# A change to a kernel

A Trainium2 kernel in raw Bass. Each change is traced through the code before it is run; then its result is given, and at the end why.

## The inputs

From the reference program:

~~~python
D_MODEL = 1024
BATCH = 1
SEQ = 256
DEPTH = 1
DEC_BATCH = 8
DEC_SEQ = 1
PAST_LEN = 1024
PAGE_SIZE = 128
POOL_WINDOWS = (2, 4, 8, 16)
N_POOL_GROUPS = len(POOL_WINDOWS)
POOL_GROUP_DIM = D_MODEL // 8
D_POOL = N_POOL_GROUPS * POOL_GROUP_DIM
POOL_STATE_LEN = max(POOL_WINDOWS) - 1
HEAD_DIM = 64
N_HEADS = D_MODEL // 128
D_ATT = N_HEADS * HEAD_DIM
Q_BLOCK = 128
FORGET_BIAS_INIT = 3.0
N_BRANCHES = 2
D_IN = D_POOL + 3 * D_ATT + N_HEADS + N_BRANCHES * D_MODEL
N_EXPERT_GROUPS = 4
EXPERTS_PER_GROUP = 8
N_EXPERTS = N_EXPERT_GROUPS * EXPERTS_PER_GROUP
TOP_K_IN_GROUP = 2
D_EXPERT = D_MODEL // 2
RMS_EPS = 1e-6
kernel_name = 'hybrid_pool_fox_hmoe_step'
~~~

The reference program's inputs, by name, type and shape:

~~~text
x_prompt: float32 [1, 256, 1024]
x_sample: float32 [8, 1, 1024]
cache_k: float32 [1, 80, 128, 8, 64]
cache_v: float32 [1, 80, 128, 8, 64]
cache_logf: float32 [1, 80, 128, 8]
state_pool: float32 [1, 8, 15, 512]
page_table: int32 [8, 8]
norm_mix: float32 [1, 1024]
w_in: float32 [1, 1024, 4104]
b_forget: float32 [1, 8]
w_pool: float32 [1, 4, 128, 128]
pool_scale: float32 [1, 512]
w_up_pool: float32 [1, 512, 1024]
w_up_att: float32 [1, 512, 1024]
w_out: float32 [1, 1024, 1024]
norm_ffn: float32 [1, 1024]
w_router_group: float32 [1, 1024, 4]
b_router_group: float32 [1, 4]
w_router_expert: float32 [1, 4, 1024, 8]
b_router_expert: float32 [1, 4, 8]
w_gate: float32 [1, 32, 1024, 512]
w_up: float32 [1, 32, 1024, 512]
w_down: float32 [1, 32, 512, 1024]
norm_final: float32 [1024]
~~~

## The kernel

This version passes the check below. Parts that the changes do not touch are left out, as marked.

~~~python
import numpy as np
import concourse.bass as bass
from concourse import mybir
from contextlib import ExitStack
F32 = mybir.dt.float32
I32 = mybir.dt.int32
ALU = mybir.AluOpType
ACT = mybir.ActivationFunctionType
AX = mybir.AxisListType
P = 128
D = 1024
DK = D // P
SEQ = 256
PB = SEQ // P
NS = 8
TOK = SEQ + NS
TPAD = SEQ + 32
HEADS, HD = 8, 64
DC = HEADS * HD
CC = DC // P
PAGES = 8
# ... lines 22 to 24 left out
WINDOWS = (2, 4, 8, 16)
PLEN = 15
PAD = 16
F2 = 64 + 8
GROUPS, PER_GROUP = 4, 8
EXPERTS = GROUPS * PER_GROUP
FE = 512
FC = FE // P
EPS = 1e-6
QSCALE = HD ** -0.5
BIG = 1e30
C_U, C_Q, C_K, C_V = 0, 1, 2, 3
# ... lines 37 to 40 left out
CAP = 32
RANKS = 288
MAXOVER = 2 * TOK // CAP
QUART = D // 4
SROW = SEQ + 4 * CAP
SLOT = 4096
RING = 9
# ... lines 48 to 52 left out
def constants():
# ... lines 54 to 57 left out
    sum8 = np.zeros((P, F2))
# ... lines 59 to 69 left out
    late = {
# ... lines 71 to 74 left out
        "block": np.tile(np.arange(1, 9) * float(CAP), (P, 1)),
# ... lines 76 to 95 left out
def columns(parts):
    at, out = 0, {}
# ... lines 98 to 101 left out
def build(nc, t):
    early, late, poolc, _ = constants()
    (ce, ne), (cl, nl), (cp, np_), (cm, nm) = columns(early), columns(late), columns(poolc), columns(moe_constants())
    ctx = ExitStack()
    with ctx:
        def sb(name, shape, dt=F32):
            return ctx.enter_context(nc.sbuf_tensor(name, shape, dt))
        def sem(name):
            return ctx.enter_context(nc.semaphore(name))
        ring = sb("ring", [P, RING * SLOT + P])
        x9 = sb("x9", [P, SLOT])
        slot = [ring[:, n * SLOT:(n + 1) * SLOT] for n in range(RING)] + [x9[:]]
# ... lines 114 to 125 left out
        cpa = end8[:, 1952 + 2 * DC:1952 + 2 * DC + np_]
        C = {n: cpa[:, a:b].rearrange("p (g n) -> p g n", g=CC) for n, (a, b) in cp.items()}
# ... lines 128 to 136 stand in the diff
        E = {n: cea[:, a:b] for n, (a, b) in ce.items()}
        L = {n: cla[:, a:b] for n, (a, b) in cl.items()}
        ident = E["ident"]
        nmix = sb("nmix", [P, DK])
        nffn = sb("nffn", [P, DK])
        ones = sb("ones", [P, P])[:]
        wf = sb("wf", [P, DK, 32])
        blocks = sb("blocks", [P, 256])
        wr = sb("wr", [P, DK, EXPERTS + GROUPS])
        br = blocks[:, 0:EXPERTS + GROUPS]
# ... lines 147 to 153 left out
        part = sb("part", [P, DC])
        rootB = part[:, 0:TOK]
        stat = sb("stat", [P, 32])
# ... lines 157 to 163 stand in the diff
        NFRONT = 7150
        front = sb("front", [P, NFRONT])
        at = [0]
# ... lines 167 to 197 left out
        f_ln = mk[0:F2, 0:TOK]
        sums = carve(NS * HEADS).rearrange("p (b n) -> p b n", b=NS)
        dens, pnew = m1, scs[:, :, PAGES]
# ... lines 201 to 212 stand in the diff
        hE = carve(P).rearrange("p (c g s) -> p c g s", c=2, g=2)
        hLast = xg[:, 0:P].rearrange("p (c g s) -> p c g s", c=2, g=2)
# ... lines 215 to 231 left out
        lg = temp(3 * 36).rearrange("p (b n) -> p b n", b=3)
# ... lines 233 to 243 left out
        psum = ctx.enter_context(nc.psum_tensor("bank", [P, 8 * 512], F32))
        bank = [psum[:, i * 512:(i + 1) * 512] for i in range(8)]
# ... lines 246 to 251 stand in the diff
        taken = [sem(f"bank{i}_taken") for i in range(8)]
# ... lines 253 to 282 left out
        last_step, where, before = [-1] * FRONT, {}, {}
# ... lines 284 to 303 left out
        turn, fills, big = {}, [0] * 8, [0]
        def assign(b, *label):
            if b is None:
                b = (BIG0, BIG1)[big[0] % 2]
# ... lines 308 to 314 stand in the diff
                assign({CC * C_Q + 2: SCORES, CC * C_Q + 3: TR}.get(a), "proj", a // CC, a % CC)
# ... lines 316 to 339 left out
            elif step in ("scores", "pT"):
                for f in range(2):
                    assign((PAIR if step == "scores" else PAIRT)[f], step, a, f)
# ... lines 343 to 357 stand in the diff
            sem(n) for n in ("x_sample_in", "x_prompt_in", "early_consts_in", "late_consts_in", "norm_mix_in", "forget_weights_in",
                             "page_index_in", "pool_weights_in", "router_in", "norm_final_in", "page_forgets_in"))
        out_tok, out_pool, out_y = sem("prompt_rows_written"), sem("outputs_written_by_pool"), sem("y_written")
# ... lines 361 to 369 stand in the diff
        s_xTs, in_bf = sem("x_sample_transposed"), sem("forget_bias_in")
        s_sqd, s_xT, s_rB, s_rootB, s_hT, s_diag, s_pif, s_pi, s_zero = (sem(n) for n in (
            "second_block_squared", "x_transposed", "roots_spread", "roots_spread_copied", "hT_ready", "roots_on_diagonal",
            "page_numbers_ready", "page_numbers_spread", "windows_padded"))
        s_prod2, s_pooled, s_spool, l_pool = (sem(n) for n in (
# ... lines 375 to 380 left out
        s_rmax, s_exp, s_probs, s_merge = sem("row_max_ready"), sem("prompt_exp_ready"), sem("probs_ready"), sem("branches_merged")
        s_gsh, s_gex, s_tsh, s_tex = (sem(n) for n in ("group_logits_shifted", "group_exp_ready", "top_logits_shifted", "top_exp_ready"))
        s_rr, s_slots, s_lst, s_blk, s_wr = (sem(n) for n in (
# ... lines 384 to 405 left out
        ident8 = ident[0:NS, 0:NS]
        BLOCKS = ((2, NS), (0, P), (1, P))
        BLOCKS_AT = 6
        def count_full(*label):
            b, n = turn[label]
            return filled[b], n + 1
        def count_taken(*label):
            b, n = turn[label]
            return taken[b], n + 1
# ... lines 415 to 421 stand in the diff
            if item[0] == "V" and item[1] % 4 != 3:
                return s_vused, 3 * (item[1] // 4) + item[1] % 4 + 1
            return count_full(*last_use[item])
        def wait_loaded(eng, *item):
            eng.wait_ge((s_pages if item[0] in "KV" else s_slot)[where[item]], loaded[item])
            return slot[where[item]]
# ... lines 428 to 440 left out
        block = ctx.enter_context(nc.Block())
        @block.sync
        def _(sp):
# ... lines 444 to 465 left out
            for n, q in enumerate(FREED):
                if q < FRONT:
                    sp.wait_ge(*count_used([i for i in STREAM if where[i] == q][-1]))
                elif q == 6:
                    sp.wait_ge(*count_full("pv", CC - 1))
                    sp.wait_ge(out_tok, 16 * 3)
                elif q == 7:
                    sp.wait_ge(*count_full("merge", DK - 1))
                elif q == 8:
# ... lines 475 to 481 stand in the diff
                sp.wait_ge(s_gu if m < 2 else s_dn, e + 1)
# ... lines 483 to 520 left out
        def _(pool):
            g = nc.gpsimd
            links = [0]
            def link(ins):
                links[0] += 1
                ins.then_inc(l_pool, 1)
                pool.wait_ge(l_pool, links[0])
            for tile in (uP, winA, winB):
                ins = g.memset(tile[:, :, 0:PAD], 0.0)
# ... lines 530 to 591 left out
        def _(act):
# ... lines 593 to 599 left out
            def full(*label):
                act.wait_ge(*count_full(*label))
                return bank[turn[label][0]]
            links = [0]
            def link(ins):
                links[0] += 1
                ins.then_inc(l_act, 1)
                act.wait_ge(l_act, links[0])
            squared = [0]
            def mean_square(b, n, out):
                if squared[0]:
# ... lines 611 to 625 stand in the diff
            act.wait_ge(s_pad, 2)
            s.activation(warm, eps, ACT.Sqrt)
            for b, n in ((0, P), (2, NS)):
                act.wait_ge(*((in_xs, 16) if b == 2 else (in_xp, 16)))
                mean_square(b, n, sqout)
            act.wait_ge(s_sqd, 1)
# ... lines 632 to 637 stand in the diff
                act.dma_start(state[0:NS * PLEN, :], t["state_pool"][0].rearrange("b j n -> (b j) n")).then_inc(in_pool, 16)
# ... lines 639 to 641 left out
            def router_loads():
                act.dma_start(nffn[:], t["norm_ffn"][0].rearrange("(p k) -> p k", p=P)).then_inc(in_route, 16)
                for g in range(GROUPS):
                    act.dma_start(wr[:, :, g * PER_GROUP:(g + 1) * PER_GROUP], t["w_router_expert"][0, g].rearrange("(k p) e -> p k e", p=P)).then_inc(in_route, 16)
                act.dma_start(wr[:, :, EXPERTS:], t["w_router_group"][0].rearrange("(k p) g -> p k g", p=P)).then_inc(in_route, 16)
# ... lines 647 to 652 stand in the diff
                    scale = QSCALE if a == C_Q else 1.0
                    src = full("proj", a, n)
# ... lines 655 to 659 left out
                elif step == "nat":
                    if a in (C_Q, C_V):
                        rows = slice(0, NS if a == C_Q else 4 * NS)
# ... lines 663 to 720 left out
                elif step == "pv":
                    s.copy(attT[:, a, 0:SEQ], full("pv", a)[:, 0:SEQ]).then_inc(taken[TR], 1)
                elif step == "out":
                    act.wait_ge(s_merge, DK)
                    act.wait_ge(out_pool, 16 * 6)
# ... lines 726 to 755 stand in the diff
                    s.activation(warm, eps, ACT.Exp)
# ... lines 757 to 778 left out
            act.wait_ge(s_pad, 8)
            act.wait_ge(s_smp, n_later + EXPERTS)
            s.activation(sqend[:, 0:QUART], bank[SACC][:, 0:QUART], ACT.Square, scale=D ** -0.5, accum_out=rowsq[:, 2]).then_inc(s_sq, 1)
            act.wait_ge(s_comb, n_later + EXPERTS)
            for half in range(2):
# ... lines 784 to 794 stand in the diff
            for q in range(2, 4):
                act.dma_start(y_s[q], yq[q * CAP:q * CAP + NS]).then_inc(out_ys, 16)
        @block.vector
        def _(dve):
            v = nc.vector
            links = [0]
            def link(ins):
                links[0] += 1
                ins.then_inc(l_dve, 1)
                dve.wait_ge(l_dve, links[0])
            def full(*label):
                dve.wait_ge(*count_full(*label))
                return bank[turn[label][0]]
            v.memset(eps, EPS).then_inc(s_pad, 1)
            v.memset(rowsq[:], 1.0).then_inc(s_pad, 1)
            v.memset(ones, 1.0).then_inc(s_pad, 1)
# ... lines 811 to 817 stand in the diff
                dve.wait_ge(s_rt, count)
                link(v.tensor_scalar(a, a, EPS, -0.5, ALU.add, ALU.mult))
                link(v.reciprocal(r, r))
# ... lines 821 to 829 stand in the diff
            dve.wait_ge(in_ce, 16)
            v.tensor_scalar(ridx[:], bank[SUM][:, 0:NS], float(RUNS), E["row"], ALU.mult, ALU.add).then_inc(s_ridx, 1)
            dve.wait_ge(in_xp, 16)
            dve.wait_ge(s_pad, 2)
            v.scalar_tensor_tensor(sqout2, x[:, 1], 1.0 / D, x[:, 1], ALU.mult, ALU.mult, accum_out=rowsq[:, 1]).then_inc(s_sqd, 1)
# ... lines 835 to 837 left out
            for b, n in BLOCKS:
                ins = v.tensor_scalar(diag[0:n, b, 0:n], ident[0:n, 0:n], root[0:n, b], None, ALU.mult)
# ... lines 840 to 844 left out
            dve.wait_ge(s_rootB, 1)
            v.tensor_tensor(hT[:, :, SEQ:TOK], hT[:, :, SEQ:TOK], rootB[:, SEQ:TOK].unsqueeze(1).to_broadcast([P, DK, NS]), ALU.mult).then_inc(s_hT, 1)
            for k in range(DK):
# ... lines 848 to 856 stand in the diff
                        dve.wait_ge(in_bf, 16 * 2)
                        v.tensor_scalar(f_z, full("fsum")[0:F2, 0:TOK], bf[:, 0:1], None, ALU.add).then_inc(s_fz, 1)
                        dve.wait_ge(s_fz, 1)
                        v.tensor_scalar(f_min, f_z, 0.0, None, ALU.min).then_inc(taken[CHAIN], 1)
# ... lines 861 to 896 left out
                    elif step == "sprod":
                        dve.wait_ge(*count_taken("proj", C_K, CC - 1))
                        link(v.memset(prod, 0.0))
                        for f in range(2):
                            r = slice(HD * f, HD * f + HD)
                            ins = v.tensor_tensor(prod[r, f], sT[r, C_Q], sT[r, C_K], ALU.mult)
# ... lines 903 to 906 left out
                    elif step == "pool":
                        src = full("pool")
                        for n in range(CC):
                            ins = v.scalar_tensor_tensor(pooledT[:, n, SEQ:TOK], sT[:, C_U, n], 1.0 / WINDOWS[n] - 1.0, src[:, n * NS:(n + 1) * NS], ALU.mult, ALU.add)
# ... lines 911 to 930 left out
                    elif step == "dsums":
                        dve.wait_ge(s_pex, 1)
                        v.tensor_reduce(sums, pvals.rearrange("p b j h -> p b h j"), AX.X, ALU.add).then_inc(s_psm, 1)
                        for f in range(2):
                            r = slice(HD * f, HD * f + HD)
                            ins = v.tensor_tensor(prod[r, 0], sT[r, C_V], pnew.rearrange("p b (c f) -> p f c b", f=2)[r, f], ALU.mult)
                        link(ins)
                        link(v.tensor_tensor(dens, full("den")[:, 0:NS * HEADS].rearrange("p (b n) -> p b n", b=NS), pnew, ALU.add))
                        for f in range(2):
                            r = slice(HD * f, HD * f + HD)
                            ins = v.reciprocal(prod[r, 1], dens.rearrange("p b (c f) -> p f c b", f=2)[r, f])
# ... lines 942 to 945 left out
                        link(v.tensor_tensor(prod[:, 0, :, four], full("datt", a)[:, 0:4 * CC].rearrange("p (c b) -> p c b", c=CC), prod[:, 0, :, four], ALU.add))
# ... lines 947 to 967 left out
                    elif step == "up":
                        dve.wait_ge(*count_taken("gate", a))
                        v.scalar_tensor_tensor(gates[:, a], gates[:, a], 1.0, full("up", a)[:, 0:TOK], ALU.add, ALU.mult).then_inc(taken[turn["up", a][0]], 1)
                    elif step == "merge":
                        dve.wait_ge(*count_taken("gate", DK + a))
                        dve.wait_ge(*count_taken("up", a))
                        v.scalar_tensor_tensor(gates[:, DK + a], gates[:, DK + a], 1.0, full("merge", a)[:, 0:TOK], ALU.add, ALU.mult).then_inc(taken[turn["merge", a][0]], 1)
# ... lines 975 to 1014 stand in the diff
                link(v.tensor_reduce(top, values, AX.X, ALU.max))
# ... lines 1016 to 1025 left out
            def turned(n, first=False):
                dve.wait_ge(s_xt, n + 1)
                for c in range(2):
                    ins = v.tensor_tensor(xgT[:, c], bank[GATHER][:, c * P:(c + 1) * P].rearrange("p (g s) -> p g s", g=4),
                                          nq[:, c].unsqueeze(2).to_broadcast([P, 4, CAP]), ALU.mult)
                    if first and c == 0:
                        ins.then_inc(s_xgE, 1)
# ... lines 1033 to 1039 stand in the diff
                by_group = r_oh.unsqueeze(3).to_broadcast([P, 3, GROUPS, PER_GROUP])
                link(v.tensor_tensor(ra.rearrange("p b (g e) -> p b g e", g=GROUPS), lg[:, :, 0:EXPERTS].rearrange("p b (g e) -> p b g e", g=GROUPS), by_group, ALU.mult))
# ... lines 1042 to 1055 left out
                v.scalar_tensor_tensor(rankp, full("ranks")[:, 0:96].rearrange("p (b n) -> p b n", b=3), 1.0, rr, ALU.add, ALU.mult).then_inc(taken[BIG0], 1)
# ... lines 1057 to 1085 left out
                link(v.tensor_scalar(over, cs, L["part"], None, ALU.is_le))
# ... lines 1087 to 1102 left out
            def rows(n, i, b=TDOWN):
# ... lines 1104 to 1131 left out
            def later_block(r):
# ... lines 1133 to 1143 left out
                turned(r + EXPERTS)
                gate_up(r + EXPERTS)
# ... lines 1146 to 1152 stand in the diff
            dve.wait_ge(s_comb, n_later + EXPERTS)
            ysq = yst.rearrange("p b (q n) -> p q b n", q=4)
# ... lines 1155 to 1169 stand in the diff
            v.scalar_tensor_tensor(yq, bank[SACC][:, 0:QUART], root[:, 2], normq, ALU.mult, ALU.mult).then_inc(s_fin, 1)
        @block.tensor
        def _(pe):
            m = nc.tensor
            def free(*label):
                b, n = turn[label]
# ... lines 1176 to 1202 stand in the diff
                    for g in range(4):
                        last = m.matmul(bank[GATHER][CAP * g:CAP * (g + 1), 0:QUART], sel[0:n, i, b], h2[0:n, b, g * QUART:(g + 1) * QUART],
# ... lines 1205 to 1230 left out
            def combine(n, i):
# ... lines 1232 to 1237 left out
                for b in range(PB):
                    for g in range(4):
                        rows = slice(CAP * g, CAP * (g + 1))
                        last = m.matmul(acc[:, g, b], back[rows, i, b * P:(b + 1) * P], ysb[rows, i], start=False, stop=False, skip_group_check=True)
                last.then_inc(s_comb, 1)
            def keep_warm(b, n):
                m.matmul(bank[b][:, 0:n * P], ident, ident.unsqueeze(1).to_broadcast([P, n, P]), start=True, stop=True, skip_group_check=True)
# ... lines 1245 to 1273 left out
            pe.wait_ge(s_pad, 3)
            pe.wait_ge(s_diag, 1)
# ... lines 1276 to 1283 stand in the diff
                    a, n = a // CC, a % CC
                    if a == C_Q:
                        if n == 0:
                            w = wait_loaded(pe, "w", 1).rearrange("p (k n) -> p k n", k=DK // 2)
                            for c in range(CC):
                                out = free("proj", C_Q, c)
                                if c > 1:
                                    pe.wait_ge(s_hT, 2 * c + 3)
                                for k in range(4):
# ... lines 1293 to 1298 stand in the diff
                        for k in range(4, DK):
                            last = m.matmul(out[:, 0:TOK], w[:, k - 4, n * P:(n + 1) * P], hT[:, k, 0:TOK], start=False, stop=k == DK - 1)
                        last.then_inc(filled[turn["proj", C_Q, n][0]], 1)
# ... lines 1302 to 1310 left out
                elif step == "nat":
                    pe.wait_ge(*count_taken("proj", a, CC - 1))
                    if a in (C_Q, C_V):
                        out = free("natS", a)
                        for n in range(CC):
                            rows, src = (NS, sT[:, C_Q, n]) if a == C_Q else (4 * NS, sT_all[:, n])
# ... lines 1317 to 1438 left out
                elif step in ("up", "merge"):
# ... lines 1440 to 1443 left out
                    if a == 0 and step == "merge":
                        pe.wait_ge(*count_taken("datt", 1))
                        pe.wait_ge(*count_taken("pv", CC - 1))
                    src = mixedT if step == "up" else attT
                    for k in range(CC):
                        last = m.matmul(out[:, 0:TOK], w[:, k, a * P:(a + 1) * P], src[:, k], start=k == 0, stop=k == CC - 1)
# ... lines 1450 to 1500 stand in the diff
                    out = free("ranks")
                    pe.wait_ge(s_rr, 1)
                    m.matmul(out[:, 0:3 * EXPERTS], L["earlier"], rr.rearrange("p b n -> p (b n)"), start=True, stop=False, skip_group_check=True)
                    m.matmul(out[:, EXPERTS:3 * EXPERTS], ones, rr[:, 0].unsqueeze(1).to_broadcast([P, 2, EXPERTS]), start=False, stop=False, skip_group_check=True)
# ... lines 1505 to 1511 stand in the diff
                    keep_warm(PART, 2)
# ... lines 1513 to 1579 left out
            def later_block(r):
# ... lines 1581 to 1593 left out
                pe.wait_ge(s_slot[later_home[2]], 16 * r + (later_base[2] + 16))
# ... lines 1595 to 1601 stand in the diff
        "w_pool", "pool_scale", "w_up_pool", "w_up_att", "w_out", "norm_ffn", "w_router_group", "b_router_group",
# ... lines 1603 to 1621 left out
~~~

## The check

Each version is built for the chip and then run in the instruction-level simulator with its race detector on. The run must end, and the outputs must be finite and agree with the reference within bounds. A version can fail by a data race, a semaphore race, a deadlock, NaN or inf, wrong values, a read of memory that it has not written, or a refusal by the build. The simulator fills memory that was never written with NaN and refuses most reads of bytes that still belong to an earlier tile. The race detector takes semaphore waits and drains, with what follows from them, as order. Queue order serves between TensorE's matmuls and transposes, except in the row-tile case below; on another engine it does not order a compute instruction's write after an earlier compute instruction's read, whatever the distance. It also counts as data races, when nothing orders them, two engines on one PSUM bank and 32-partition quadrant, reads included; two matmuls from different row tiles of one tiling mode into one bank and quadrant; and two Pool instructions in which different Q7 cores both read or both write the same 16 partitions, the cores being counted from each operand's start partition. A wait on an engine's compute instruction covers its earlier compute instructions. Most reads of SBUF or PSUM bytes last written under another tensor's name are refused, padding included.

## Change 1, to the kernel above

~~~diff
--- before.py
+++ after.py
@@ -128,9 +128,11 @@
         lfT = end8[:, 3 * D + 96:3 * D + 608].rearrange("p (b i h) -> p b i h", b=NS, i=RLEN)
         lfC = end8[:, 3 * D + 608:3 * D + 1120].rearrange("p (b i h) -> p b i h", b=NS, i=RLEN)
         gates = end8[:, 0:NT * TOK].rearrange("p (n t) -> p n t", n=NT)
-        x = x9[:, 0:3 * D].rearrange("p (b n) -> p b n", b=3)
+        x = slot[6][:, 0:3 * D].rearrange("p (b n) -> p b n", b=3)
+        xT = x9[:, 0:DK * TPAD].rearrange("p (k n) -> p k n", k=DK)
         samp, unew = x9[:, 3 * D:3 * D + DC], x9[:, 3 * D + DC:4 * D]
-        sqmoe = x9[:, 3 * D:4 * D]
+        sqsum = x9[:, 3 * D:3 * D + TPAD]
+        sqc = x9[:, 3 * D + TPAD:3 * D + 3 * TPAD].rearrange("p (i n) -> p i n", i=2)
         hT = sb("hT", [P, DK, TPAD])
         cea = sb("cea", [P, ne])
         cla = sb("cla", [P, nl])
@@ -157,7 +159,7 @@
         hmax, hsum, hinv = (stat[:, i:i + 4].rearrange("p (f b) -> p f b", f=2) for i in (0, 4, 8))
         nmax = stat[0:NS * HEADS, 12:13]
         rs4 = stat[:, 16:20].rearrange("p (b h) -> p b h", b=PB)
-        eps, warm, halfsq, halfroot = stat[:, 20:21], stat[:, 21:22], stat[:, 22:24], stat[:, 24:25]
+        eps, warm = stat[:, 20:21], stat[:, 21:22]
         rowsq = sb("rowsq", [P, 3, 1])
         root = sb("root", [P, 3, 1])
         rowt = sb("rowt", [P, 3, 1])
@@ -201,12 +203,11 @@
         spread_p = front[:, 0:NS * PAGES * 32 + 24]
         pvals = front[:, 0:NS * PAGES * 32].rearrange("p (b j w) -> p b j w", b=NS, j=PAGES)[:, :, :, 24:]
         sqout = mixedT.rearrange("p c n -> p (c n)")[:, 0:D]
-        sqout2 = slot[6][:, 0:D]
+        sqout2 = x9[:, 3 * D:4 * D]
         h2 = carve(3 * D, 0).rearrange("p (b n) -> p b n", b=3)
         xg = carve(QUART)
         xgT = carve(QUART).rearrange("p (c g s) -> p c g s", c=2, g=4)
         sel = carve(2 * 3 * CAP).rearrange("p (i b n) -> p i b n", i=2, b=3)
-        xT1 = front[:, at[0]:at[0] + D].rearrange("p (k t) -> p k t", k=DK)
         back = carve(2 * SROW).rearrange("p (i n) -> p i n", i=2)
         gu = carve(QUART)
         sg = carve(P).rearrange("p (c g s) -> p c g s", c=2, g=2)
@@ -246,6 +247,7 @@
         BIG0, BIG1, PART, SUM, QB, CHAIN, SCORES, TR = range(8)
         PAIR, PAIRT = (SCORES, QB), (TR, SUM)
         XBANK = (BIG0, BIG1, SCORES, TR)
+        RAWX = (PART, SUM, QB, CHAIN)
         GATHER, GATEUP, TDOWN, SACC, ACC = BIG0, PART, SUM, BIG1, QB
         acc = psum[:, ACC * 512:(ACC + 4) * 512].rearrange("p (q b n) -> p q b n", q=4, b=2)
         filled = [sem(f"bank{i}_filled") for i in range(8)]
@@ -308,7 +310,6 @@
                 big[0] += 1
             turn[label] = (b, fills[b])
             fills[b] += 1
-        TPOSE = [(CHAIN, 2, range(DK)), (BIG0, 0, range(4)), (QB, 0, range(4, 8)), (BIG1, 1, range(4)), (SCORES, 1, range(4, 6)), (BIG0, 1, range(6, 8))]
         rows_of = (P, P, NS)
         for step, a in PLAN:
             if step == "proj":
@@ -343,15 +344,11 @@
             elif step == "pv":
                 assign(TR, "pv", a)
             elif step == "out":
-                for half in range(2):
-                    assign((PART, QB)[half], "opart", half), assign(SUM, "osum", half)
-                for i in range(4):
-                    assign((BIG0, BIG1, SCORES, TR)[i], "out", i)
-            elif step == "norm":
-                for i, (b, _, _) in enumerate(TPOSE):
-                    assign(b, "hT", i)
+                for c in range(DK):
+                    assign((BIG0, BIG1)[c % 2], "out", c)
+                assign(PART, "logits"), assign(BIG0, "rows", 0), assign(SUM, "rows", 1)
             elif step == "route":
-                assign(PART, "logits"), assign(SUM, "logits0"), assign(BIG0, "ranks"), assign(PART, "tables")
+                assign(BIG0, "ranks"), assign(PART, "tables")
         s_slot = [sem(f"slot{i}_loaded") for i in range(NSLOT)]
         s_pages = [sem(f"slot{i}_pages_loaded") for i in range(FRONT)]
         in_xs, in_xp, in_ce, in_cl, in_nm, in_wf, in_pidx, in_pool, in_route, in_nf, in_lfp = (
@@ -361,9 +358,10 @@
         l_dve = sem("dve_link")
         s_rt, s_half, s_prod, s_smp = (sem(n) for n in ("square_roots_ready", "first_half_squared", "half_products_ready", "sample_rows_combined"))
         out_ys = sem("y_sample_written")
-        s_hsum, s_h2 = sem("half_squares_summed"), sem("second_rows_normalised")
+        s_h2, s_xsq, s_xsum, s_nat = (sem(n) for n in ("rows_normalised", "chunk_squared", "chunk_squares_added", "residual_rows_turned"))
+        s_x2, s_xraw, s_roots = sem("raw_x_transposed"), sem("raw_x_copied"), sem("roots_ready")
         s_fin2, s_rsum = sem("second_block_ready"), sem("row_squares_summed")
-        s_sq, l_act, s_h, s_pad = sem("mean_squares_ready"), sem("act_link"), sem("rows_normalised"), sem("pads_set")
+        s_sq, l_act, s_pad = sem("mean_squares_ready"), sem("act_link"), sem("pads_set")
         s_fz, s_fexp, s_fw, s_fln, s_lf, s_lfd = (sem(n) for n in (
             "forget_logits_ready", "forget_exp", "forget_exp_plus_one", "forget_ln", "log_forget_ready", "page_forgets_summed"))
         s_ridx = sem("run_index_ready")
@@ -415,7 +413,7 @@
         last_use = {("w", i): ("proj", WHO[i][1], CC - 1) for i in range(4)}
         last_use.update({("g", n): ("gate", GPS * n + GPS - 1) for n in range(4)})
         last_use.update({("V", b): ("dpv", b // 4) for b in range(NS)})
-        last_use.update({("up", 0): ("up", DK - 1), ("up", 1): ("merge", DK - 1), ("out", 0): ("out", PB - 1), ("out", 1): ("out", 2 * PB - 1)})
+        last_use.update({("up", 0): ("up", DK - 1), ("up", 1): ("merge", DK - 1), ("out", 0): ("out", DK // 2 - 1), ("out", 1): ("out", DK - 1)})
         def count_used(item):
             if item[0] == "K":
                 return s_kused, 4 * item[1] + 4
@@ -475,7 +473,6 @@
                     sp.wait_ge(s_merge, DK)
                 else:
                     sp.wait_ge(s_inj, 1)
-                    sp.wait_ge(s_h2, 1)
                 load_matrix(sp, *ORDER[n], q)
             def slot_used(n):
                 e, m = ORDER[n - NSLOT]
@@ -611,15 +608,6 @@
                     act.wait_ge(s_sq, squared[0])
                 squared[0] += 1
                 s.activation(out[0:n, :], x[0:n, b, :], ACT.Square, scale=D ** -0.5, accum_out=rowsq[0:n, b]).then_inc(s_sq, 1)
-            def half_square(half):
-                act.wait_ge(*count_taken("out", PB * half + 1))
-                act.wait_ge(s_sq, squared[0])
-                squared[0] += 1
-                s.activation(sqmoe[:, 0:512], x[:, 1, half * 512:(half + 1) * 512], ACT.Square, scale=D ** -0.5, accum_out=halfsq[:, half:half + 1]).then_inc(s_sq, 1)
-            def turned_rows(i, n):
-                if i in (1, 2):
-                    act.wait_ge(*count_full("out", PB))
-                return full("hT", i)[:, 0:n * P].rearrange("p (k t) -> p k t", k=n)
             def square_root(blocks, count):
                 act.wait_ge(s_sq, count)
                 s.activation(root[:, blocks], rowsq[:, blocks], ACT.Sqrt, bias=eps).then_inc(s_rt, 1)
@@ -632,6 +620,9 @@
             square_root(slice(0, 3), 2)
             act.wait_ge(s_rB, 1)
             s.copy(rootB, bank[CHAIN][:, 0:TOK]).then_inc(s_rootB, 1)
+            for i in range(DK // 2):
+                act.wait_ge(s_x2, i + 1)
+                s.copy(xT[:, 2 * i:2 * i + 2, 0:SEQ], bank[RAWX[i]].rearrange("p (k n) -> p k n", k=2)).then_inc(s_xraw, 1)
             def late_loads():
                 act.dma_start(cla[:], t["c_late"]).then_inc(in_cl, 16)
                 act.dma_start(cpa[:], t["c_pool"]).then_inc(in_pool, 16)
@@ -647,6 +638,8 @@
                 act.dma_start(br[:, 0:EXPERTS], t["b_router_expert"][0].rearrange("g e -> (g e)").partition_broadcast(P)).then_inc(in_route, 16)
                 act.dma_start(br[:, EXPERTS:], t["b_router_group"].rearrange("o n -> (o n)").partition_broadcast(P)).then_inc(in_route, 16)
             late_loads()
+            act.wait_ge(s_x2, DK // 2 + 1)
+            s.copy(xT[:, :, SEQ:TOK], bank[SUM][:, 0:DK * NS].rearrange("p (k t) -> p k t", k=DK)).then_inc(s_xraw, 1)
             for step, a in PLAN:
                 if step == "proj":
                     a, n = a // CC, a % CC
@@ -726,30 +719,29 @@
                     act.dma_start(cma, t["c_pay"]).then_inc(in_moe, 16)
                     for g in range(4):
                         act.dma_start(normq[g * CAP:(g + 1) * CAP], t["norm_final"][g * QUART:(g + 1) * QUART].partition_broadcast(CAP)).then_inc(in_nq, 16)
-                    for half in range(2):
-                        src = full("opart", half)
-                        act.wait_ge(filled[SUM], turn["osum", half][1])
-                        s.copy(part[:], src[:]).then_inc(taken[turn["opart", half][0]], 1)
+                    act.wait_ge(out_tok, 16 * 3)
+                    for c in range(DK):
+                        act.wait_ge(*count_taken("out", c))
+                        if c > 2:
+                            act.wait_ge(s_xsum, c - 2)
+                        s.activation(sqc[:, c % 2, 0:TOK] if c else sqsum[:, 0:TOK], xT[:, c, 0:TOK], ACT.Square, scale=D ** -0.5).then_inc(s_xsq, 1)
                 elif step == "norm":
-                    act.wait_ge(out_tok, 16 * 3)
                     act.wait_ge(s_pad, 7)
                     s.activation(warm, eps, ACT.Sqrt)
-                    act.wait_ge(*count_taken("osum", 1))
-                    mean_square(2, NS, sqmoe)
-                    half_square(0)
-                    s.copy(hT[:, 0:4, 0:P], turned_rows(1, 4)).then_inc(taken[TPOSE[1][0]], 1)
-                    s.copy(xT1[:, 0:4], turned_rows(3, 4)).then_inc(taken[TPOSE[3][0]], 1)
-                    act.wait_ge(*count_taken("out", PB))
-                    mean_square(0, P, sqmoe)
-                    square_root(slice(0, 3, 2), 5)
-                    s.copy(hT[:, 4:8, 0:P], turned_rows(2, 4)).then_inc(taken[TPOSE[2][0]], 1)
-                    s.copy(hT[:, :, SEQ:TOK], full("hT", 0)[:, 0:DK * NS].rearrange("p (k t) -> p k t", k=DK)).then_inc(taken[TPOSE[0][0]], 1)
-                    half_square(1)
-                    s.copy(xT1[:, 6:8], turned_rows(5, 2)).then_inc(taken[TPOSE[5][0]], 1)
-                    act.wait_ge(s_hsum, 1)
-                    s.activation(root[:, 1], rowsq[:, 1], ACT.Sqrt, bias=eps).then_inc(s_rt, 1)
-                    act.wait_ge(s_hsum, 2)
-                    s.activation(h2[:, 1].rearrange("t (k p) -> t p k", k=DK), x[:, 1].rearrange("t (p k) -> t p k", k=DK), ACT.Copy, scale=root[:, 1]).then_inc(s_h2, 1)
+                    src = full("logits")
+                    s.activation(root[:, 0:2, 0], src[:, 108:110], ACT.Sqrt, bias=eps)
+                    s.activation(root[0:NS, 2], src[0:NS, 110:111], ACT.Sqrt, bias=eps[0:NS]).then_inc(s_rt, 1)
+                    act.wait_ge(s_roots, 1)
+                    for i in range(2):
+                        src = full("rows", i)
+                        s.activation(h2[0:NS, 2].rearrange("t (k p) -> t p k", k=DK)[:, 64 * i:64 * i + 64], src[0:NS].rearrange("t (p k) -> t p k", k=DK),
+                                     ACT.Copy, scale=root[0:NS, 2]).then_inc(taken[(BIG0, SUM)[i]], 1)
+                    for b in range(PB):
+                        act.wait_ge(s_nat, b + 1)
+                        for q in range(4):
+                            ins = s.activation(h2[:, b].rearrange("t (k p) -> t p k", k=DK)[:, 32 * q:32 * q + 32], acc[:, q, b].rearrange("t (p k) -> t p k", k=DK),
+                                               ACT.Copy, scale=root[:, b])
+                    ins.then_inc(s_h2, 1)
                 elif step == "route":
                     act.wait_ge(s_inj, 1)
                     act.dma_start(normf, t["norm_final"].partition_broadcast(P)).then_inc(in_nf, 16)
@@ -784,11 +776,11 @@
                 if half:
                     act.wait_ge(s_prod, 1)
                 for b in range(PB):
-                    act.wait_ge(s_sq, 7 + 2 * half + b)
+                    act.wait_ge(s_sq, 3 + 2 * half + b)
                     s.activation(sqend[:, 0:512].rearrange("p (q n) -> p q n", q=2), acc[:, 2 * half:2 * half + 2, b], ACT.Square, scale=D ** -0.5,
                                  accum_out=rs4[:, b, half:half + 1]).then_inc(s_sq, 1)
             act.wait_ge(s_rsum, 2)
-            square_root(slice(0, 3), 11)
+            square_root(slice(0, 3), 7)
             act.wait_ge(s_rsum, 3)
             s.activation(yst[:, 1], yst[:, 1], ACT.Copy, scale=root[:, 1]).then_inc(s_fin2, 1)
             act.wait_ge(s_fin, 2)
@@ -811,7 +803,7 @@
             v.memset(bf[:], 0.0)
             v.memset(wf[:], 0.0).then_inc(s_pad, 1)
             v.memset(nmax, 0.0).then_inc(s_pad, 1)
-            v.memset(hT[:, :, TOK:TPAD], 0.0).then_inc(s_pad, 1)
+            v.memset(xT[:, :, TOK:TPAD], 0.0).then_inc(s_pad, 1)
             def roots(blocks, squares, count):
                 a, r, t2 = rowsq[:, blocks], root[:, blocks], rowt[:, blocks]
                 dve.wait_ge(s_sq, squares)
@@ -821,9 +813,6 @@
                 link(v.tensor_tensor(t2, r, r, ALU.mult))
                 link(v.tensor_tensor(t2, t2, a, ALU.mult))
                 return v.scalar_tensor_tensor(r, t2, 1.5, r, ALU.add, ALU.mult)
-            def normalise(b, n):
-                v.tensor_scalar(h2[0:n, b].rearrange("t (k p) -> t p k", k=DK), x[0:n, b].rearrange("t (p k) -> t p k", k=DK), root[0:n, b], None,
-                                ALU.mult).then_inc(s_h, 1)
             dve.wait_ge(in_pidx, 16)
             v.tensor_copy(pidf[:], pidx[:]).then_inc(s_pif, 1)
             dve.wait_ge(s_pi, 1)
@@ -848,9 +837,11 @@
                 dve.wait_ge(s_xT, 1 + k // 2)
                 src = bank[XBANK[k // 2]][:, (k % 2) * SEQ:(k % 2 + 1) * SEQ]
                 v.scalar_tensor_tensor(hT[:, k, 0:SEQ], src, nmix[:, k:k + 1], rootB[:, 0:SEQ], ALU.mult, ALU.mult).then_inc(s_hT, 1)
-            def add_out(i):
-                xs = x[:, i % PB, i // PB * 512:(i // PB + 1) * 512]
-                v.scalar_tensor_tensor(xs, full("out", i)[:], 0.5, xs, ALU.mult, ALU.add).then_inc(taken[turn["out", i][0]], 1)
+            def add_squares(c):
+                dve.wait_ge(s_xsq, c + 1)
+                if c > 1:
+                    dve.wait_ge(s_xsum, c - 1)
+                v.tensor_tensor(sqsum[:, 0:TOK], sqsum[:, 0:TOK], sqc[:, c % 2, 0:TOK], ALU.add).then_inc(s_xsum, 1)
             def run_plan():
                 for step, a in PLAN:
                     if step == "fsum":
@@ -975,40 +966,27 @@
                         dve.wait_ge(*count_taken("merge", a))
                         v.tensor_tensor(hT[:, a, 0:TOK], gates[:, a], gates[:, DK + a], ALU.add).then_inc(s_merge, 1)
                     elif step == "out":
-                        for half in range(2):
-                            xs = x[0:NS, 2, half * 512:(half + 1) * 512]
-                            v.scalar_tensor_tensor(xs, full("osum", half)[0:NS], 0.5, xs, ALU.mult, ALU.add).then_inc(taken[SUM], 1)
-                            add_out(half)
+                        dve.wait_ge(s_xraw, DK // 2 + 1)
+                        for c in range(DK):
+                            v.scalar_tensor_tensor(xT[:, c, 0:TOK], full("out", c)[:, 0:TOK], 0.5, xT[:, c, 0:TOK], ALU.mult, ALU.add).then_inc(taken[turn["out", c][0]], 1)
+                            if c > 1:
+                                add_squares(c - 1)
                     elif step == "norm":
-                        dve.wait_ge(s_merge, DK)
+                        dve.wait_ge(in_route, 16 * (GROUPS + 4))
                         dve.wait_ge(out_pool, 16 * 6)
                         dve.wait_ge(out_tok, 16 * 3)
-                        add_out(2)
-                        link(roots(slice(0, 3, 2), 5, 2))
-                        normalise(2, NS)
-                        normalise(0, P)
-                        dve.wait_ge(in_route, 16 * (GROUPS + 4))
-                        add_out(3)
-                        dve.wait_ge(s_sq, 6)
-                        v.tensor_tensor(rowsq[:, 1], halfsq[:, 0:1], halfsq[:, 1:2], ALU.add).then_inc(s_hsum, 1)
-                        src = full("hT", 4)
-                        v.tensor_copy(xT1[:, 4:6], src[:, 0:256].rearrange("p (k t) -> p k t", k=2)).then_inc(taken[TPOSE[4][0]], 1)
-                        dve.wait_ge(s_hsum, 1)
-                        link(v.tensor_scalar(halfroot, rowsq[:, 1], EPS, -0.5, ALU.add, ALU.mult))
-                        src = full("logits0")
                         v.memset(wE, 0.0)
                         link(v.memset(lg[:, 2], 0.0))
-                        for b, at in ((0, 0), (2, 36)):
-                            n = rows_of[b]
-                            ins = v.scalar_tensor_tensor(lg[0:n, b], src[0:n, at:at + 36], root[0:n, b], br[0:n], ALU.mult, ALU.add)
-                        ins.then_inc(taken[SUM], 1)
-                        a, r, t2 = halfroot, root[:, 1], rowt[:, 1]
-                        dve.wait_ge(s_rt, 3)
+                        src = full("logits")
+                        v.tensor_scalar(rowsq[:, 0:2, 0], src[:, 108:110], EPS, -0.5, ALU.add, ALU.mult)
+                        link(v.tensor_scalar(rowsq[0:NS, 2], src[0:NS, 110:111], EPS, -0.5, ALU.add, ALU.mult))
+                        r, t2 = root[:], rowt[:]
+                        dve.wait_ge(s_rt, 2)
                         link(v.reciprocal(r, r))
                         link(v.tensor_tensor(t2, r, r, ALU.mult))
-                        link(v.tensor_tensor(t2, t2, a, ALU.mult))
-                        v.scalar_tensor_tensor(r, t2, 1.5, r, ALU.add, ALU.mult).then_inc(s_hsum, 1)
-                        dve.wait_ge(s_hsum, 2)
+                        link(v.tensor_tensor(t2, t2, rowsq[:], ALU.mult))
+                        v.scalar_tensor_tensor(r, t2, 1.5, r, ALU.add, ALU.mult).then_inc(s_roots, 1)
+                        dve.wait_ge(s_roots, 1)
                     elif step == "route":
                         route()
             def first_of_equals(out, values, top, n, scratch):
@@ -1033,7 +1011,10 @@
                 ins.then_inc(s_xgT, 1)
             def route():
                 src = full("logits")
-                v.scalar_tensor_tensor(lg[:, 1], src[:, 0:36], root[:, 1], br[:], ALU.mult, ALU.add).then_inc(taken[PART], 1)
+                for b in (2, 0, 1):
+                    n = rows_of[b]
+                    ins = v.scalar_tensor_tensor(lg[0:n, b], src[0:n, 36 * b:36 * b + 36], root[0:n, b], br[0:n], ALU.mult, ALU.add)
+                ins.then_inc(taken[PART], 1)
                 dve.wait_ge(*count_taken("logits"))
                 grp = lg[:, :, EXPERTS:]
                 first_of_equals(r_oh, grp, r_gm, GROUPS, r_t4)
@@ -1146,7 +1127,7 @@
                 hidden(r + EXPERTS)
                 rows(r + EXPERTS, 0)
             n_later = later_blocks(dve, later_block)
-            dve.wait_ge(s_sq, 6)
+            dve.wait_ge(l_dve, links[0])
             v.memset(rowsq[:], 1.0).then_inc(s_pad, 1)
             dve.wait_ge(in_nf, 16)
             dve.wait_ge(in_nq, 16 * 4)
@@ -1155,15 +1136,15 @@
             nfq = normf.rearrange("p (q n) -> p q n", q=4)
             for half in (1, 0):
                 if half == 0:
-                    dve.wait_ge(s_sq, 9)
+                    dve.wait_ge(s_sq, 5)
                 qs = slice(2 * half, 2 * half + 2)
                 v.tensor_tensor(ysq[:, qs], acc[:, qs], nfq[:, qs].unsqueeze(2).to_broadcast([P, 2, PB, QUART]), ALU.mult).then_inc(s_prod, 1)
             dve.wait_ge(s_ssum, 1)
             v.tensor_copy(rowsq[:, 2], bank[GATEUP][:, 0:1]).then_inc(s_rsum, 1)
-            dve.wait_ge(s_sq, 11)
+            dve.wait_ge(s_sq, 7)
             v.tensor_tensor(rowsq[:, 0:2], rs4[:, :, 0:1], rs4[:, :, 1:2], ALU.add).then_inc(s_rsum, 1)
             dve.wait_ge(s_rsum, 2)
-            roots(slice(0, 3), 11, 4).then_inc(s_rsum, 1)
+            roots(slice(0, 3), 7, 3).then_inc(s_rsum, 1)
             dve.wait_ge(s_rsum, 3)
             dve.wait_ge(s_prod, 2)
             v.tensor_scalar(yst[:, 0], yst[:, 0], root[:, 0], None, ALU.mult).then_inc(s_fin, 1)
@@ -1176,27 +1157,25 @@
                 if n:
                     pe.wait_ge(taken[b], n)
                 return bank[b]
-            def transposes(i):
-                k, b, chunks = TPOSE[i]
-                out = free("hT", i)
-                pe.wait_ge(*(count_taken("osum", 1) if b == 2 else count_taken("out", b + chunks[0] // 4 * PB)))
-                n = rows_of[b]
-                for c in chunks:
-                    at = c - chunks[0]
-                    last = m.transpose(out[:, at * n:(at + 1) * n], x[0:n, b, c * P:(c + 1) * P], ident[0:n, 0:n])
-                last.then_inc(filled[k], 1)
+            def turned_logits(out, c):
+                pe.wait_ge(*count_taken("out", c))
+                for b, n in enumerate(rows_of):
+                    m.matmul(out[0:n, 36 * b:36 * b + 36], xT[:, c, b * P:b * P + n], wr[:, c], start=(b, c) == (0, 0), stop=False, skip_group_check=True)
+            def square_sums(out, src, last):
+                for b, n in enumerate(rows_of):
+                    ins = m.matmul(out[0:n, 108 + b:109 + b], src[:, b * P:b * P + n], ones[:, 0:1], start=False, stop=last, skip_group_check=True)
+                return ins
             def inject():
-                for i in range(2 * PB):
-                    pe.wait_ge(*count_taken("out", i))
-                pe.wait_ge(*count_taken("osum", 1))
                 pe.wait_ge(*count_taken("datt", 1))
-                for i in range(len(TPOSE)):
-                    pe.wait_ge(*count_taken("hT", i))
-                for q in range(4):
-                    m.matmul(bank[ACC + q], ident, x[:, 0:PB, q * QUART:(q + 1) * QUART], start=True, stop=False, skip_group_check=True)
-                for g in range(4):
-                    last = m.matmul(bank[SACC][CAP * g:CAP * (g + 1), 0:QUART], ident[0:NS, 0:CAP], x[0:NS, 2, g * QUART:(g + 1) * QUART],
-                                    start=True, stop=False, skip_group_check=True)
+                for b in range(PB):
+                    for c in range(DK):
+                        last = m.matmul(acc[:, c // 2, b, c % 2 * P:(c % 2 + 1) * P], xT[:, c, b * P:(b + 1) * P], ident,
+                                        start=b == 0 and c % 2 == 0, stop=False, skip_group_check=True)
+                    last.then_inc(s_nat, 1)
+                for c in range(DK):
+                    g = c // 2
+                    last = m.matmul(bank[SACC][CAP * g:CAP * (g + 1), c % 2 * P:(c % 2 + 1) * P], xT[:, c, SEQ:TPAD], ident,
+                                    start=c % 2 == 0, stop=False, skip_group_check=True)
                 last.then_inc(s_inj, 1)
             def gather(i):
                 for b, n in BLOCKS:
@@ -1276,8 +1255,17 @@
             for b, n in BLOCKS:
                 last = m.matmul(bank[CHAIN][:, b * P:b * P + n], ones[0:n], diag[0:n, b, 0:n], start=True, stop=True)
             last.then_inc(s_rB, 1)
-            for _ in range(6):
-                m.matmul(bank[SUM][:, 0:P], ident, ident, start=True, stop=True)
+            for i in range(DK // 2):
+                if i == 1:
+                    pe.wait_ge(s_ridx, 1)
+                elif i == 2:
+                    pe.wait_ge(s_hT, 1)
+                elif i == 3:
+                    pe.wait_ge(s_rootB, 1)
+                for c in (2 * i, 2 * i + 1):
+                    for b in range(PB):
+                        last = m.transpose(bank[RAWX[i]][:, (c % 2) * SEQ + b * P:(c % 2) * SEQ + (b + 1) * P], x[:, b, c * P:(c + 1) * P], ident)
+                last.then_inc(s_x2, 1)
             pe.wait_ge(s_pad, 6)
             for step, a in PLAN:
                 if step == "proj":
@@ -1293,6 +1281,10 @@
                                     if not c:
                                         pe.wait_ge(s_hT, max(k, 1) + 2)
                                     m.matmul(out[:, 0:TOK], w[:, k, c * P:(c + 1) * P], hT[:, k, 0:TOK], start=k == 0, stop=False)
+                            pe.wait_ge(s_xraw, DK // 2)
+                            for c in range(DK):
+                                last = m.transpose(bank[SUM][:, c * NS:(c + 1) * NS], x[0:NS, 2, c * P:(c + 1) * P], ident8)
+                            last.then_inc(s_x2, 1)
                             pe.wait_ge(s_hT, DK + 1)
                         w = wait_loaded(pe, "w", 2).rearrange("p (k n) -> p k n", k=DK // 2)
                         out = bank[turn["proj", C_Q, n][0]]
@@ -1450,51 +1442,31 @@
                     last.then_inc(filled[turn[step, a][0]], 1)
                 elif step == "out":
                     w = [slot[where["out", i]].rearrange("p (k n) -> p k n", k=DK) for i in range(2)]
-                    for half in range(2):
-                        wait_loaded(pe, "out", half)
-                        out = free("opart", half)
+                    logits = free("logits")
+                    pe.wait_ge(s_wr, 1)
+                    for c in range(DK):
+                        half, at = c // (DK // 2), c % (DK // 2)
+                        if at == 0:
+                            wait_loaded(pe, "out", half)
+                        out = free("out", c)
                         for k in range(DK):
-                            pe.wait_ge(s_merge, k + 1)
-                            g = 32 * (k % 4)
-                            last = m.matmul(out[g:g + 32, :], hT[:, k, SEQ:TPAD], w[half][:, k], start=k < 4, stop=k >= 4)
-                        last.then_inc(filled[turn["opart", half][0]], 1)
-                    for i in range(2 * PB):
-                        out = free("out", i)
-                        half, b = i // PB, i % PB
-                        for k in range(DK):
-                            if k == 4 and i >= PB:
-                                for block in ((1, 3), (2, 0))[i - PB]:
-                                    transposes(block)
-                            last = m.matmul(out[:], hT[:, k, b * P:(b + 1) * P], w[half][:, k], start=k == 0, stop=k == DK - 1)
-                        last.then_inc(filled[turn["out", i][0]], 1)
-                        if i < 2:
-                            out = free("osum", i)
-                            pe.wait_ge(*count_taken("opart", i))
-                            m.matmul(out[0:NS, :], E["sum8"][:, 0:NS], part[:], start=True, stop=True).then_inc(filled[SUM], 1)
-                elif step == "norm":
-                    out, out0 = free("logits"), free("logits0")
-                    pe.wait_ge(s_wr, 1)
-                    for i in range(1, 3):
-                        pe.wait_ge(*count_taken("hT", i))
-                    for k in range(DK):
-                        m.matmul(out0[:, 0:36], hT[:, k, 0:P], wr[:, k], start=k == 0, stop=k == DK - 1)
-                    transposes(4)
-                    transposes(5)
-                    pe.wait_ge(*count_taken("hT", 0))
-                    for k in range(DK):
-                        last = m.matmul(out0[0:NS, 36:72], hT[:, k, SEQ:TOK], wr[:, k], start=k == 0, stop=k == DK - 1)
-                    last.then_inc(filled[SUM], 1)
-                    pe.wait_ge(*count_taken("hT", 3))
-                    for k in range(4):
-                        m.matmul(out[:, 0:36], xT1[:, k], wr[:, k], start=k == 0, stop=False)
-                    for i in range(4, 6):
-                        pe.wait_ge(*count_taken("hT", i))
-                    for k in range(4, DK):
-                        last = m.matmul(out[:, 0:36], xT1[:, k], wr[:, k], start=False, stop=k == DK - 1)
-                    last.then_inc(filled[PART], 1)
+                            if not c:
+                                pe.wait_ge(s_merge, k + 1)
+                            last = m.matmul(out[:, 0:TOK], w[half][:, k, at * P:(at + 1) * P], hT[:, k, 0:TOK], start=k == 0, stop=k == DK - 1)
+                        last.then_inc(filled[turn["out", c][0]], 1)
+                        if c:
+                            turned_logits(logits, c - 1)
+                    pe.wait_ge(s_xsum, DK - 2)
+                    square_sums(logits, sqsum, False)
+                    turned_logits(logits, DK - 1)
+                    pe.wait_ge(s_xsq, DK)
+                    square_sums(logits, sqc[:, (DK - 1) % 2], True).then_inc(filled[PART], 1)
+                    for i in range(2):
+                        out = free("rows", i)
+                        for c in range(4 * i, 4 * i + 4):
+                            last = m.transpose(out[0:NS, c % 4 * P:(c % 4 + 1) * P], xT[:, c, SEQ:TOK], ident)
+                        last.then_inc(filled[(BIG0, SUM)[i]], 1)
                 elif step == "route":
-                    pe.wait_ge(*count_taken("datt", 1))
-                    keep_warm(CHAIN, 4)
                     inject()
                     pe.wait_ge(*count_taken("logits"))
                     keep_warm(PART, 1)
@@ -1505,7 +1477,6 @@
                     m.matmul(out[:, 2 * EXPERTS:3 * EXPERTS], ones, rr[:, 1], start=False, stop=True, skip_group_check=True).then_inc(filled[BIG0], 1)
                     keep_warm(PART, 2)
                     pe.wait_ge(*count_taken("ranks"))
-                    pe.wait_ge(s_h, 2)
                     pe.wait_ge(s_h2, 1)
                     pe.wait_ge(s_sel, 1)
                     gather(0)
@@ -1595,7 +1566,7 @@
                 down(later_home[2], range(FC)).then_inc(s_dn, 1)
                 combine(r + EXPERTS, 0)
             n_later = later_blocks(pe, later_block)
-            pe.wait_ge(s_sq, 7)
+            pe.wait_ge(s_sq, 3)
             pe.wait_ge(s_gusb, n_later + EXPERTS)
             m.matmul(bank[GATEUP][:, 0:1], M["same"], rowsq[:, 2], start=True, stop=True).then_inc(s_ssum, 1)
 _INS = ["x_prompt", "x_sample", "cache_k", "cache_v", "cache_logf", "state_pool", "page_table", "norm_mix", "w_in", "b_forget",
~~~

### Trace

1. Hunks in order.
- `x` moves to `slot[6]`; `xT` [P,8,288], `sqsum`, `sqc` are carved from `x9`.
- `halfsq`, `halfroot` go.
- `sqout2` moves to `x9[:, 3072:4096]`; `xT1` goes.
- `RAWX` = banks 2, 3, 4, 5.
- `TPOSE` goes.
- Turns: "out" 0..7 on BIG0/BIG1, "logits" PART, "rows" BIG0 and SUM.
- New semaphores `s_xsq`, `s_xsum`, `s_nat`, `s_x2`, `s_xraw`, `s_roots`; `s_h`, `s_hsum` go.
- `last_use` of "out" becomes 3 and 7.
- SP drops its `s_h2` wait for slot 9.
- ACT: two helpers go; copies RAWX and SUM into `xT`; squares per chunk; new "norm"; `s_sq` counts lowered.
- DVE: pads `xT`; `add_squares`; new "out", "norm", `route` head; end counts lowered.
- PE: `turned_logits`, `square_sums`, new `inject`, raw transposes, new "out"; `s_h` wait goes; `s_sq` 7 becomes 3.

2. Space. `xT` takes columns 0..2303 of `x9`, `sqsum` 3072..3359, `sqc` 3360..3935, all inside 4096. No tensor grows.

3. Raw transposes. i=1 (SUM) waits `s_ridx`, raised by the DVE read of `bank[SUM]`. i=2 (QB) waits `s_hT` 1; the earlier reader of QB is in lines left out. i=3 (CHAIN) waits `s_rootB`, raised by the ACT copy out of CHAIN. i=0 (PART) has no wait; earlier use of PART is left out. Each bank gets 2×256 = 512 columns. ACT copy i waits `s_x2` i+1. The sample transposes into SUM wait `s_xraw` 4, which covers copy 1 out of SUM.

4. Can `act.wait_ge(s_x2, 5)` ahead of the plan loop hang? PE raises the fifth count at Q, n=0, after `free("proj", C_Q, c)` and `s_xraw` 4. The Q step waits on `s_hT` chunk by chunk, 2c+3 for SCORES and TR, which fits first use of the XBANK banks. PLAN itself is left out. On the printed lines PE needs nothing from ACT's loop here.

5. `x` in `slot[6]`. Its last printed read is the sample transposes at Q, n=0. SP refills slot 6 after `count_full("pv", 3)`, a later PE instruction, which covers them. Other tenants of slot 6 are in lines left out. `sqsum` and `sqc` overlap `samp`/`unew`; ACT waits `out_pool` 96 and `out_tok` 48 before its first square.

6. "out" loop by hand.
- c=0: PE fills BIG0; DVE waits `s_xraw` 5, adds into `xT[:,0]`; ACT squares into `sqsum`, `s_xsq`=1.
- c=1: ACT writes `sqc[:,1]`, `s_xsq`=2.
- c=2: DVE runs `add_squares(1)`, waits `s_xsq` 2, `s_xsum`=1.
- c=3: ACT rewrites `sqc[:,1]` after `s_xsum` 1, the add that read it.
- c=7: ACT waits `s_xsum` 5 (the read of chunk 5 in `sqc[:,1]`); DVE runs `add_squares(6)`, `s_xsum`=6.
PE waits `s_xsum` 6 for `sqsum` (chunks 0..6) and `s_xsq` 8 for `sqc[:,1]` (chunk 7). All eight chunks are summed once, and each wait points to an earlier chunk, so there is no cycle.

7. Accumulation in PART. Only (b,c)=(0,0) has `start`; it writes 128 partitions, so by the Trainium skill's "PSUM — Partial Sum Buffer" it clears the bits of the whole bank in all quadrants. Blocks 1 and 2 (columns 36..107) and columns 108..110 are disjoint: first write overwrites, later ones add. Feature index: `half*512 + at*128` = c*128, the same as `xT[:, c]` and `wr[:, c]`. Values hold.

8. "norm": who reads PART after `filled[PART]`?
ACT: `src = full("logits")`, then `s.activation(root[:, 0:2, 0], src[:, 108:110], ACT.Sqrt, ...)` and the read of `src[0:NS, 110:111]` that raises `s_rt` to 2.
DVE: `src = full("logits")`, then `v.tensor_scalar(rowsq[:, 0:2, 0], src[:, 108:110], ...)` and the read of `src[0:NS, 110:111]`.
Both are released by the same increment. Is one placed after the other? DVE's `dve.wait_ge(s_rt, 2)` stands after its two reads. ACT's only earlier wait in the step is `s_pad` 7. DVE's "norm" body is printed whole and holds no `s_pad` increment; an increment placed later, in `route`, would sit behind `s_rt` 2 and could not release ACT. ACT's `s_roots` wait comes after its reads. So two engines read bank 2 on all four quadrants with no order either way. The same PSUM page states that a ScalarE read against a VectorE read on one bank and quadrant collides, and the check counts it as a data race, reads included. In the old code only DVE read the logits banks, and ACT took its roots from `rowsq` in SBUF.

9. `inject` against the `h2` copies. `acc` is "p (q b n)": bank QB+q holds b=0 in columns 0..255 and b=1 in 256..511. PE raises `s_nat` to 1 after b=0 and goes straight on to write `acc[:, c//2, 1, ...]`. ACT waits `s_nat` 1 and reads `acc[:, q, 0]` for q=0..3, banks 4..7. PE has no wait between the two b trips, and ACT's earlier waits (`full("rows", 1)`, `s_roots`) cover nothing of b=1. A TensorE write and a ScalarE read share bank and quadrant unordered: a second conflict, later in the program than step 8.

10. Other parts of `inject`. SACC is BIG1, last read by DVE for "out" 7; `turned_logits(logits, 7)` waited for that. The flags give one `start` per bank (b=0, even c) and one per quadrant of SACC. `xT[:, c, 256:288]` includes the pad, set by DVE under `s_pad` 6, which PE waits for. `hT`'s pad has no printed reader left.

11. `h2` layout. `acc[:, q, b]` holds features 256q + 8p' + k = 8(32q+p') + k, which matches p = 32q..32q+31. The sample rows give 512 features per bank, 64 values of p. PE's `s_h2` wait is on ACT's last copy and covers the sample copies, replacing `s_h`.

12. Counts. `s_sq`: 2 early, 3 for the sample square, 4..7 for the four halves; waits 3+2·half+b, 5 and 7 agree. `s_rt`: 1, 2, 3 agree with DVE's 2 and 3. Slot 9 after `s_inj`: PE has already waited `s_xsq` 8 and `s_xsum` 6, which cover ACT's and DVE's reads of `x9`; ACT's `h2` copies now read PSUM, so the dropped `s_h2` wait is not needed. The final `rowsq` memset follows a wait on `l_dve`, which covers DVE's last read of `rowsq`.

13. Weighing. Values, counts, flags and space close. Two PSUM bank conflicts remain, both resting on printed lines and both unordered on every schedule. The first met is ACT and DVE reading PART columns 108..110 after `filled[PART]`; the second is ACT reading `acc` b=0 while PE writes b=1. A build refusal or an earlier fault in the lines left out is possible but not shown. The forecast is a data race reported at the "norm" step.

Verdict before the run: it fails with a data race (chance of passing: 5 in 100).

### Result

The version failed with a data race.

~~~text
PsumBankConflict: PSUM bank conflict (core 0): Activation READ(bank) and the earlier DVE READ(bank) both use PSUM bank 2, partitions 0-31, and nothing orders them: the earlier instruction is DVE instruction #240 and engine Activation is only synchronized with DVE instructions through #236.
Prior Instruction I-1559 : DVE TensorScalarPtr out=[dt.float32@rowsq_set+2:[[3, 8], [1, 1]]] in=[dt.float32@bank_set+1134:[[4096, 8], [1, 1]], 0.000001, -0.5] op0=AluOpType.add reverse0=False op1=AluOpType.mult reverse1=False apply_transpose=False is_tensor_scalar_addr=False is_scalar_tensor_tensor=False is_tensor_tensor_scan=False negate_second_output=False  update:S[dve_link]++1
Current Instruction I-837 : ACT Activation wait:S[bank2_filled]>=4 out=[dt.float32@root_set:[[3, 128], [1, 2]]] in=[dt.float32@bank_set+1132:[[4096, 128], [1, 2]], dt.float32@stat_set+20:[[32, 128], [1, 1]], 1, 0] func=ActivationFunctionType.Sqrt 
~~~

## Trying a fix

Step 8 found it: I-837 is ACT's first Sqrt (offset 1132, bank 2 column 108), I-1559 is DVE's sample-row read (1134, column 110), DVE #240. DVE's `s_rt` wait must precede its reads. Step 9's conflict needs ACT to await both `s_nat` increments.

~~~diff
--- before.py
+++ after.py
@@ -738,5 +738,5 @@
                                      ACT.Copy, scale=root[0:NS, 2]).then_inc(taken[(BIG0, SUM)[i]], 1)
                     for b in range(PB):
-                        act.wait_ge(s_nat, b + 1)
+                        act.wait_ge(s_nat, PB)
                         for q in range(4):
                             ins = s.activation(h2[:, b].rearrange("t (k p) -> t p k", k=DK)[:, 32 * q:32 * q + 32], acc[:, q, b].rearrange("t (p k) -> t p k", k=DK),
@@ -979,8 +979,8 @@
                         link(v.memset(lg[:, 2], 0.0))
                         src = full("logits")
+                        dve.wait_ge(s_rt, 2)
                         v.tensor_scalar(rowsq[:, 0:2, 0], src[:, 108:110], EPS, -0.5, ALU.add, ALU.mult)
                         link(v.tensor_scalar(rowsq[0:NS, 2], src[0:NS, 110:111], EPS, -0.5, ALU.add, ALU.mult))
                         r, t2 = root[:], rowt[:]
-                        dve.wait_ge(s_rt, 2)
                         link(v.reciprocal(r, r))
                         link(v.tensor_tensor(t2, r, r, ALU.mult))
~~~

ACT raises `s_rt` to 2 after both its PART reads, without needing DVE's, so the moved wait orders the engines and adds no cycle. At `s_nat` 2 PE has finished all writes of `inject` to banks 4 to 7; its next write there follows `s_h2`. No count or space changes. The remaining risk is a later fault in the new `h2` path or in left-out lines, which the stopped run never reached. Chance of passing: 80 in 100.

The patched version passed the check.

The pass confirms that ordering both readers of PART clears the reported race, and that the patched version meets no later fault in the simulator (it was not run on a chip). It is a real cure. The `s_nat` hunk, tested only together with the other, is not proven alone. It gives up ACT's copying of b=0 while PE still writes b=1; a wait per bank would also order that pair. The move of the `s_rt` wait is likewise one choice among others: making ACT wait for both DVE reads would also order the readers of PART.

## Why change 1 failed

The rule: two engines on one PSUM bank and quadrant must be ordered, reads included. The check states it, and the Trainium skill's "PSUM — Partial Sum Buffer" adds that a ScalarE read overlapping a VectorE read raises `PSUM_COLLISION` with wrong data on trn2, so results on a chip could be wrong when the two overlap (not run). Before the change ACT took its roots from `rowsq` in SBUF.

The trace in hindsight. Step 8 decided it, and it holds. It placed the overlap on all four quadrants; the message names one pair, on partitions 0-31. The result settles step 13's doubt about a build refusal. The pass of the patched version then shows that steps 3 to 5, which rested on left-out lines (earlier users of QB, PART and slot 6, and PLAN), hid no fault that the check finds. Step 9's conflict was never reported by a run: the first error came before it, and the patched version orders that pair as well.

To carry over. When a change puts a second engine on a PSUM bank, reading or writing, or lets a reader start on part of a bank that TensorE is still filling, check that waits, direct or through a third engine, order the two accesses per bank and quadrant, whatever columns they touch. A shared wait on the producer's semaphore does not order two readers.
